# A change to a kernel

A Trainium2 kernel in raw Bass. Each change is traced through the code before it is run; then its result is given, and at the end why.

## The inputs

From the reference program:

~~~python
D_MODEL = 2048
BATCH = 1
SEQ = 256
DEPTH = 2
MEM_LEN = 256
N_EVEN = (DEPTH + 1) // 2
N_ODD = DEPTH // 2
WIDTH_A = D_MODEL // 2
WIDTH_B = D_MODEL // 2
POOL_WINDOWS = (2, 4, 8, 16)
N_POOL_GROUPS = len(POOL_WINDOWS)
POOL_GROUP = WIDTH_A // N_POOL_GROUPS
HGRN_HEAD_DIM = 128
HGRN_HEADS = WIDTH_B // HGRN_HEAD_DIM
HGRN_CHUNK = 32
SB_HEAD_DIM = 128
SB_HEADS = D_MODEL // SB_HEAD_DIM
SB_BLOCK = 128
XA_HEADS = 4
XA_HEAD_DIM = D_MODEL // XA_HEADS
EVEN_IN = 2 * WIDTH_A + 4 * WIDTH_B
ODD_IN = 4 * D_MODEL
EPS = 1e-6
kernel_name = 'hybrid_pool_hgrn2_stickbreak_block'
_drawn_inputs = setup_inputs
def setup_inputs(seed: int = 0) -> dict:
    key = jax.random.key(seed)
    ks = jax.random.split(key, 20)
    f32 = jnp.float32
    nrm = lambda k, shape, s: jax.random.normal(k, shape, f32) * s
    return {
        'x': nrm(ks[0], (BATCH, SEQ, D_MODEL), 1.0),
        'mem': nrm(ks[1], (BATCH, MEM_LEN, D_MODEL), 1.0),
        'norm_mix_g': 1.0 + nrm(ks[2], (DEPTH, D_MODEL), 0.02),
        'norm_xa_g': 1.0 + nrm(ks[3], (DEPTH, D_MODEL), 0.02),
        'norm_mem_g': 1.0 + nrm(ks[4], (DEPTH, D_MODEL), 0.02),
        'final_norm_g': 1.0 + nrm(ks[5], (D_MODEL,), 0.02),
        'w_in_even': nrm(ks[6], (N_EVEN, D_MODEL, EVEN_IN), D_MODEL ** -0.5),
        'pool_w': nrm(ks[7], (N_EVEN, N_POOL_GROUPS, POOL_GROUP, POOL_GROUP), POOL_GROUP ** -0.5),
        'pool_scale': 1.0 + nrm(ks[8], (N_EVEN, WIDTH_A), 0.02),
        'hgrn_lower_bounds': nrm(ks[9], (N_EVEN + 1, WIDTH_B), 0.1),
        'hgrn_norm_g': 1.0 + nrm(ks[10], (N_EVEN, WIDTH_B), 0.02),
        'w_out_even': nrm(ks[11], (N_EVEN, WIDTH_A + WIDTH_B, D_MODEL), (WIDTH_A + WIDTH_B) ** -0.5),
        'w_in_odd': nrm(ks[12], (N_ODD, D_MODEL, ODD_IN), D_MODEL ** -0.5),
        'w_out_odd': nrm(ks[13], (N_ODD, D_MODEL, D_MODEL), D_MODEL ** -0.5),
        'xa_wq': nrm(ks[14], (DEPTH, D_MODEL, D_MODEL), D_MODEL ** -0.5),
        'xa_wkv': nrm(ks[15], (DEPTH, D_MODEL, 2 * D_MODEL), D_MODEL ** -0.5),
        'xa_wo': nrm(ks[16], (DEPTH, D_MODEL, D_MODEL), D_MODEL ** -0.5),
    }
def setup_inputs(seed=0):
    import zlib
    import numpy as np
    out = dict(_drawn_inputs(seed))
    spreads = {}
    factors = {'norm_xa_g': 8.0,
     'norm_mem_g': 8.0,
     'final_norm_g': 2.742,
     'pool_scale': 8.0,
     'hgrn_norm_g': 7.436}
    for name, (base, spread) in spreads.items():
        noise = np.random.default_rng([zlib.crc32(name.encode()), seed]).standard_normal(out[name].shape)
        drawn = base * np.exp(spread * noise) if base else spread * noise
        out[name] = __import__('jax').numpy.asarray(drawn.astype(out[name].dtype))
    for name, factor in factors.items():
        out[name] = (out[name] * factor).astype(out[name].dtype)
    return out
~~~

## The kernel

This version passes the check below. Parts that the changes do not touch are left out, as marked.

~~~python
from contextlib import ExitStack
import concourse.bass as bass
from concourse import mybir
ALU = mybir.AluOpType
ACT = mybir.ActivationFunctionType
AX = mybir.AxisListType
F32 = mybir.dt.float32
F32R = mybir.dt.float32r
P = 128
D = 2048
S = 256
KT = D // P
CH = 256
NP = 4
KP = KT // NP
EPS = 1e-6
HC = 32
# ... lines 18 to 36 left out
C_KV0, C_POOL, C_GATE, C_HGRN, C_OUT0, C_XQ0, C_OX0 = 0, 16, 20, 24, 40, 48, 56
# ... lines 38 to 40 left out
def build(nc, x, mem, params, consts, inv_count, pool_w, w_in_even, w_out_even, w_in_odd, w_out_odd,
          xa_wq, xa_wkv, xa_wo, out, stop=None):
    with ExitStack() as ctx:
# ... lines 44 to 47 left out
        raw = sb("raw", [P, NP, KP, CH])
        wpair = sb("wpair", [P, KT, 2, CH], F32R)
        xpair = sb("xpair", [P, KT, 2, S], F32R)
        ypair = sb("ypair", [P, KT, 2, S], F32R)
        xT = sb("xT", [P, KT, S])
        xkT = sb("xkT", [P, KT, S])
# ... lines 54 to 59 left out
        tmp = sb("tmp", [P, 2, 2, S])
# ... lines 61 to 66 left out
        ps = ctx.enter_context(nc.psum_tensor("ps", [P, 8, 512], F32))
# ... lines 68 to 112 left out
        mem_in = [sem(f"mem_in{p}") for p in range(NP)]
        raw_in = [sem(f"raw_in{p}") for p in range(NP)]
        hi_ready = sem("hi_ready")
        lo_ready = sem("lo_ready")
        piece_done = sem("piece_done")
        evac_done = sem("evac_done")
        xpair_ready = sem("xpair_ready")
        ypair_ready = sem("ypair_ready")
        names = """squares_done diag_ready tr_done tr_hi xt_done eps_ready acc_ready acc_zero stats_done rs_raw rs_root rs_ready mem_keys mem_values
# ... lines 122 to 136 left out
        def _(sp):
            def load_chunk(c, w, col):
                for p in range(NP):
                    sp.wait_ge(lo_ready, c * 4 + (p + 1))
                    sp.dma_start(raw[:, p], w[:, KP * p:KP * (p + 1), bass.ds(col, CH)]).then_inc(raw_in[p], 16)
            def plain(c0, w, n_chunks, first=0):
                with sp.Fori(first, n_chunks // 2, 1) as it:
# ... lines 144 to 148 left out
            def load_memory(p):
                cols = slice(p * D // NP, (p + 1) * D // NP)
                sp.dma_start(xv[:, :, cols], mem_v[:, :, cols]).then_inc(mem_in[p], 16)
            def load_piece(c, p, w, col):
                sp.wait_ge(lo_ready, c * 4 + (p + 1))
                sp.dma_start(raw[:, p], w[:, KP * p:KP * (p + 1), col:col + CH]).then_inc(raw_in[p], 16)
            for p in range(NP):
# ... lines 156 to 160 left out
            for p in range(NP):
                cols = slice(p * D // NP, (p + 1) * D // NP)
# ... lines 163 to 165 left out
            plain(C_KV0, W_kv[0], 16, first=2)
# ... lines 167 to 170 left out
            plain(C_POOL, W_ine, 8)
# ... lines 172 to 178 left out
            for p in range(NP):
                load_memory(p)
            plain(C_KV1, W_kv[1], 16)
            with sp.Fori(0, 8, 1) as it:
                for j in range(4):
                    load_chunk(it * 4 + (C_SB + j), W_ino, it * CH + j * D)
            plain(C_OUT1, W_outo, 8)
            plain(C_XQ1, W_q[1], 8)
            plain(C_OX1, W_o[1], 8)
            for half in range(2):
                for r in range(2):
                    cols = slice(half * D // 2, (half + 1) * D // 2)
                    sp.wait_ge(fin_out[half][r], 2)
                    sp.dma_start(out[0, r * P:(r + 1) * P, cols], xv[:, r, cols]).then_inc(out_done, 16)
            sp.wait_ge(out_done, 64)
        @block.tensor
        def _(pe):
            mm, tr = nc.tensor.matmul, nc.tensor.transpose
            def piece(c, parity, p, operand, mode, ready=None):
                if p == 0:
                    pe.wait_ge(evac_done, c + 1)
                pe.wait_ge(lo_ready, c * 4 + (p + 5))
# ... lines 201 to 213 stand in the diff
                    piece(c, parity, p, operand, mode, ready)
                    for at, work in hooks:
                        if at == p:
                            work()
            def transposes(src, batches, landed, free):
                for b in batches:
                    landed(b)
                    if b >= 4:
                        pe.wait_ge(free[0], free[1] + b - 3)
                    for kk in range(2):
                        for r in range(2):
                            k = 2 * b + kk
                            last = tr(ps[:, 4 + b % 4, kk * S + r * P:kk * S + (r + 1) * P],
                                      src[:, r, k * P:(k + 1) * P], ident)
                    last.then_inc(s["tr_done"], 1)
            def spread_sums(n, free):
                pe.wait_ge(s["diag_ready"], n)
                pe.wait_ge(free[0], free[1])
                for r in range(2):
                    last = mm(ps[:, 7, r * P:(r + 1) * P], ones, diag[:, r, :], start=True, stop=True,
                              skip_group_check=True)
                last.then_inc(s["stats_done"], 1)
            def stats(n, columns=False):
                pe.wait_ge(s["acc_ready"], n)
                bank = ps[:, 7, :]
                last = mm(bank[:, 0:S], ones, acc[:, 0, :], start=True, stop=not columns, skip_group_check=True)
                for r in range(2 if columns else 0):
                    last = mm(bank[:, S + r:S + r + 1], acc[:, 0, r * P:(r + 1) * P], ones[:, 0:1],
                              start=False, stop=(r == 1), skip_group_check=True)
                last.then_inc(s["stats_done"], 1)
            def kv(c0, first=0, ready=None):
                with pe.Fori(first, 4, 1) as it:
                    for j in range(2):
                        chunk(it * 2 + (c0 + j), j, ypair, "T", ready if j == 0 else None)
                with pe.Fori(4, 8, 1) as it:
                    for j in range(2):
                        chunk(it * 2 + (c0 + j), j, ypair, "N")
            def out_stage(c0, ready, heads=None, hooks=(), last_hooks=()):
                if heads is None:
                    chunk(c0, 0, ypair, "T", ready, hooks)
                else:
                    attend(heads, XA_HEADS - 1, c0, ypair, ready, at=0)
                chunk(c0 + 1, 1, ypair, "T")
                with pe.Fori(1, 3 if last_hooks else 4, 1) as it:
                    for j in range(2):
                        chunk(it * 2 + (c0 + j), j, ypair, "T")
                if last_hooks:
                    chunk(c0 + 6, 0, ypair, "T")
                    chunk(c0 + 7, 1, ypair, "T", hooks=last_hooks)
            def attend(base, h, c, operand, ready, at):
                n = h + (base + 1)
                def scores():
                    pe.wait_ge(s["xa_q"], n * 2)
                    pe.wait_ge(ypair_ready, h * 2 + (40 if base else 16))
                    for r in range(2):
                        for k in range(4):
                            last = mm(ps[:, 4, r * S:(r + 1) * S], xq_q[:, k, r * P:(r + 1) * P],
                                      xkT[:, bass.ds(h * 4 + k, 1), :].rearrange("p a b -> p (a b)"),
                                      start=(k == 0), stop=(k == 3), skip_group_check=True)
                    last.then_inc(s["xa_scores"], 1)
                def turn():
# ... lines 275 to 279 left out
                def mix_values():
                    pe.wait_ge(s["xa_ptlo"], n)
                    pe.wait_ge(s["xa_vlo"], n)
                    for b in range(4):
                        for m in range(2):
                            for v_part, p_part in ((0, 0), (0, 1), (1, 0)):
                                last = mm(ps[:, 6 + b // 2, (b % 2) * S:(b % 2 + 1) * S],
# ... lines 287 to 290 left out
                            last.then_inc(s["xa_pv"], 1)
                chunk(c, 0, operand, "T", ready, ((at, scores), (at + 1, turn), (at + 2, mix_values)))
            def xq_stage(c0, base, x_ready, n_stats):
                chunk(c0, 0, xpair, "T", x_ready, hooks=((3, lambda: stats(n_stats)),))
                chunk(c0 + 1, 1, xpair, "T")
                with pe.Fori(1, XA_HEADS, 1) as it:
                    attend(base, it - 1, it * 2 + c0, xpair, None, at=1)
                    chunk(it * 2 + (c0 + 1), 1, xpair, "T")
            pe.nop().then_inc(piece_done, 4)
            pe.wait_ge(ident_in, 32)
            def mem_quarter(p):
                transposes(xv, range(2 * p, 2 * p + 2), lambda b: pe.wait_ge(mem_in[b // 2], 16), (ypair_ready, 0))
            mem_quarter(0)
            for p in range(NP):
                if p + 1 < NP:
                    mem_quarter(p + 1)
                piece(0, 0, p, ypair, "T", (ypair_ready, 0))
            chunk(1, 1, ypair, "T", hooks=((1, lambda: (
                pe.wait_ge(const_in, 16),
                spread_sums(1, (ypair_ready, 8)))),))
            chunk(2, 0, ypair, "T", hooks=((3, lambda: (
                pe.wait_ge(x_in, 64),
                pe.wait_ge(s["rs_raw"], 1),
                transposes(x_nat, range(0, 4), lambda b: None, None))),))
            chunk(3, 1, ypair, "T", hooks=((3, lambda: transposes(x_nat, range(4, 8), lambda b: None, (xpair_ready, 0))),))
            kv(C_KV0, first=2)
            for c in range(C_POOL, C_GATE):
                chunk(c, c % 2, xpair, "T", hooks=((3, lambda: spread_sums(2, (xpair_ready, 8))),) if c == C_POOL else ())
            def pool_product(g):
                def work():
                    pe.wait_ge(pool_in, 32)
                    pe.wait_ge(s["mixed_ready"], g + 1)
                    if g >= 2:
                        pe.wait_ge(s["pool_y"], 2 * (g - 1))
                    for b in range(2):
                        for t in range(2):
                            last = mm(ps[:, 4 + g % 2, b * S:(b + 1) * S], pool_wt[:, g, t, b * P:(b + 1) * P],
                                      pool_u[:, 2 * g + t, :], start=(t == 0), stop=(t == 1), skip_group_check=True)
                    last.then_inc(s["pool_mm"], 1)
                return work
            for g in range(4):
                chunk(C_GATE + g, g % 2, xpair, "T", hooks=((3, pool_product(g)),))
            def hgrn(it, pipelined):
                def key_transposes():
                    pe.wait_ge(s["hg_keys"], it + 1)
                    for a in range(4):
                        last = tr(ps[:, 4, a * P:(a + 1) * P], hg_ke[:, a // 2, (a % 2) * P:(a % 2 + 1) * P], ident)
                    last.then_inc(s["hg_ktr"], 1)
                def chunk_updates():
                    pe.wait_ge(s["hg_kcopy"], it + 1)
                    pe.wait_ge(s["hg_values"], it + 1)
                    for a in range(4):
                        h, t = a // 2, a % 2
                        for n in range(P // HC):
                            rows = slice(n * HC, (n + 1) * HC)
                            last = mm(ps[:, 4 + n, a * P:(a + 1) * P], hg_ken[rows, a, :],
                                      hg_i[rows, t, h * P:(h + 1) * P], start=True, stop=True,
                                      skip_group_check=True, tile_position=(n * HC, 0))
                    last.then_inc(s["hg_u"], 1)
                def intra_scores():
                    pe.wait_ge(s["hg_query"], it + 1)
                    pe.wait_ge(s["hg_state"], it * 14 + 14)
                    for a in range(4):
                        t = slice((a % 2) * P, (a % 2 + 1) * P)
                        last = mm(ps[:, 4, a * P:(a + 1) * P], hg_kt[:, a // 2, t], hg_q[:, a // 2, t],
# ... lines 356 to 358 left out
                chunk(c, 0, xpair, "T", hooks=hgrn_tail(it - 1, 1, 3) if pipelined else ())
                chunk(c + 1, 1, xpair, "N")
                chunk(c + 2, 0, xpair, "T", hooks=((2, key_transposes), (3, chunk_updates)))
                chunk(c + 3, 1, xpair, "T", hooks=((3, intra_scores),))
            def hgrn_tail(it, at, turn_at):
                def outputs():
                    pe.wait_ge(s["hg_scores_m"], it + 1)
                    for h in range(2):
                        for t in range(2):
                            a = 2 * h + t
                            mm(ps[:, 5, a * P:(a + 1) * P], hg_sc[:, a, :], hg_i[:, t, h * P:(h + 1) * P],
                               start=(a == 0), stop=False, skip_group_check=True)
                    for h in range(2):
                        for n in range(1, NHC):
                            a, band = 2 * h + n // 4, (n % 4) * HC
                            last = mm(ps[band:band + HC, 5, a * P:(a + 1) * P], hg_q[:, h, n * HC:(n + 1) * HC],
                                      hg_st[:, h, n - 1, :], start=False, stop=(h == 1 and n == NHC - 1),
                                      skip_group_check=True, tile_position=(0, band))
                    last.then_inc(s["hg_omm"], 1)
                def turn():
                    pe.wait_ge(s["hg_y0"], it + 1)
                    for a in range(4):
                        last = tr(ps[:, 6, a * P:(a + 1) * P], hg_on[:, a, :], ident)
                    last.then_inc(s["hg_otr"], 1)
                return ((at, outputs), (turn_at, turn))
            hgrn(0, False)
            with pe.Fori(1, 4, 1) as it:
                hgrn(it, True)
            out_stage(C_OUT0, (ypair_ready, 8), hooks=hgrn_tail(3, 0, 1))
            xq_stage(C_XQ0, 0, (xpair_ready, 8), 1)
            def mem1_quarter(p):
                return lambda: transposes(xv, range(2 * p, 2 * p + 2), lambda b: pe.wait_ge(mem_in[b // 2], 32),
                                          (ypair_ready, 24))
            out_stage(C_OX0, (ypair_ready, 16), heads=0, last_hooks=tuple((p, mem1_quarter(p)) for p in range(NP)))
            chunk(C_KV1, 0, ypair, "T", (ypair_ready, 24), hooks=((2, lambda: (
                pe.wait_ge(ypair_ready, 32),
                stats(2, columns=True))),))
            chunk(C_KV1 + 1, 1, ypair, "T")
            kv(C_KV1, first=1)
            with pe.Fori(0, 8, 1) as it:
                def logits():
                    pe.wait_ge(s["sb_kr"], it + 1)
                    for h in range(2):
                        mm(ps[:, 4 + h, 0:P], sb_q[:, h, 0:P], sb_k[:, h, 0:P],
                           start=True, stop=False, skip_group_check=True)
                        mm(ps[:, 4 + h, P:3 * P], sb_q[:, h, P:S], sb_k[:, h, :],
                           start=False, stop=True, skip_group_check=True).then_inc(s["sb_z"], 1)
                def turn():
                    for h in range(2):
                        pe.wait_ge(s["sb_am"], it * 2 + (h + 1))
                        for b in range(3):
                            last = tr(ps[:, 4 + h, b * P:(b + 1) * P], sb_a[:, h, b * P:(b + 1) * P], ident)
                        last.then_inc(s["sb_tr"], 1)
                def mix_values():
                    pe.wait_ge(s["sb_vr"], it + 1)
                    pe.wait_ge(s["sb_at"], it * 2 + 2)
                    for h in range(2):
                        v = slice(h * P, (h + 1) * P)
                        mm(ps[:, 6, h * S:(h + 1) * S], sb_v[:, 0, v], sb_at[:, h, 0:S],
                           start=(h == 0), stop=False, skip_group_check=True)
                        last = mm(ps[:, 6, h * S + P:(h + 1) * S], sb_v[:, 1, v], sb_at[:, h, S:S + P],
                                  start=False, stop=(h == 1), skip_group_check=True)
                    last.then_inc(s["sb_av"], 1)
                c = it * 4 + C_SB
                chunk(c, 0, xpair, "T", (xpair_ready, 16))
                chunk(c + 1, 1, xpair, "T")
                chunk(c + 2, 0, xpair, "N", hooks=((1, logits),))
                chunk(c + 3, 1, xpair, "T", hooks=((2, turn), (3, mix_values)))
            out_stage(C_OUT1, (ypair_ready, 32))
            xq_stage(C_XQ1, XA_HEADS, (xpair_ready, 24), 3)
# ... lines 429 to 434 left out
            pe.wait_ge(evac_done, C_END + 1)
# ... lines 436 to 439 left out
            pe.wait_ge(evac_done, C_END + 2)
            transpose_block(1, 2)
            pe.wait_ge(s["acc_ready"], 4)
            for n, part in enumerate((acc[:, 0:1], sq)):
                if n:
                    pe.wait_ge(s["x_sq"], 24 + 8)
                for r in range(2):
                    for b in range(1 + n):
                        last = mm(ps[:, 7, S + r:S + r + 1], part[:, b, r * P:(r + 1) * P], ones[:, 0:1],
# ... lines 449 to 452 left out
            pe.wait_ge(s["rs_raw"], 6)
            transpose_block(1, 3)
        @block.scalar
        def _(act):
            fn = nc.scalar.activation
            def split_hi(c, p):
                act.wait_ge(raw_in[p], c * 16 + 16)
                act.wait_ge(piece_done, c * 4 + (p + 1))
                fn(wpair[:, KP * p:KP * (p + 1), 0, :], raw[:, p], ACT.Copy).then_inc(hi_ready, 1)
            def slot(c, steps=(), convert=True):
                for p in range(NP):
                    if convert:
                        split_hi(c + 1, p)
                    for at, work in steps:
                        if at == p:
                            work()
            def rs_root(n, dst=rs, width=S + 2):
                act.wait_ge(s["rs_raw"], n)
                fn(dst[:, 0:width], dst[:, 0:width], ACT.Sqrt).then_inc(s["rs_root"], 1)
# ... lines 472 to 476 left out
            def transposed_x(batches):
                for b in batches:
                    act.wait_ge(s["tr_done"], 8 + b + 1)
                    fn(xT[:, 2 * b:2 * b + 2, :], ps[:, 4 + b % 4, :].rearrange("p (a b) -> p a b", a=2), ACT.Copy)
                    for kk in range(2):
                        last = fn(xpair[:, 2 * b + kk, 0, :], ps[:, 4 + b % 4, kk * S:(kk + 1) * S], ACT.Copy,
                                  scale=prm("mix0", 2 * b + kk, 1))
                    last.then_inc(s["tr_hi"], 1)
            def transposed_mem(gain, tr0, batches=range(8)):
                for b in batches:
                    act.wait_ge(s["tr_done"], tr0 + b + 1)
                    for kk in range(2):
                        last = fn(ypair[:, 2 * b + kk, 0, :], ps[:, 4 + b % 4, kk * S:(kk + 1) * S], ACT.Copy,
                                  scale=prm(gain, 2 * b + kk, 1))
                    last.then_inc(s["tr_hi"], 1)
            def out_stage(c0, heads=None, pair=True, steps=(), after=None):
                def hi(it, j):
                    def work():
                        act.wait_ge(s["xg_ready"], n_xg + it * 2 + (j + 1))
                        k = it * 4 + 2 * j
                        fn(xpair[:, bass.ds(k, 2), 0, :], out_xg, ACT.Copy).then_inc(s["xg_hi"], 1)
# ... lines 498 to 511 left out
            def attend(base, h, at):
# ... lines 513 to 525 left out
                def hi():
                    for b in range(2):
                        act.wait_ge(s["xa_pv"], n * 2 + (b - 1))
                        fn(ypair[:, bass.ds(h * 4 + 2 * b, 2), 0, :],
# ... lines 530 to 543 left out
            for p in range(NP):
# ... lines 545 to 554 left out
            with act.Fori(2, C_POOL // 2, 1) as it:
# ... lines 556 to 558 left out
            for c in range(C_POOL, C_GATE):
                slot(c, ((3, lambda: rs_root(2)),) if c == C_POOL else ())
            for g in range(4):
                def gate_sigmoid():
                    act.wait_ge(s["pool_g"], g + 1)
                    fn(pool_sig, tmp[:, g % 2], ACT.Sigmoid).then_inc(s["pool_sig_ready"], 1)
                    act.wait_ge(s["pool_y"], 2 * (g + 1))
                    fn(ypair[:, 2 * g:2 * g + 2, 0, :], tmp[:, g % 2], ACT.Copy).then_inc(s["y_hi"], 1)
                slot(C_GATE + g, ((3, gate_sigmoid),))
            def hgrn(it, pipelined):
# ... lines 569 to 585 left out
                def gate():
                    act.wait_ge(s["hg_gate"], it + 1)
                    fn(hg_sg, tmp[:, 1], ACT.Sigmoid).then_inc(s["hg_gsig"], 1)
# ... lines 589 to 593 left out
            def hgrn_tail(it, at, turn_at):
# ... lines 595 to 604 left out
                def output_hi():
                    act.wait_ge(s["hg_y1"], it + 1)
                    fn(ypair[:, bass.ds(it * 2 + 8, 2), 0, :], hg_o, ACT.Copy).then_inc(s["y_hi"], 1)
# ... lines 608 to 615 left out
            out_stage(C_OX0, heads=0, after=tuple((p, mem1_hi(p)) for p in range(NP)))
# ... lines 617 to 621 left out
            with act.Fori(0, 8, 1) as it:
# ... lines 623 to 641 left out
                def gate():
                    act.wait_ge(s["sb_gate"], it + 1)
                    fn(sb_sg, tmp[:, 1], ACT.Sigmoid).then_inc(s["sb_gsig"], 1)
                    act.wait_ge(s["sb_y"], it + 1)
                    fn(ypair[:, bass.ds(it * 2, 2), 0, :], tmp[:, 1], ACT.Copy).then_inc(s["y_hi"], 1)
# ... lines 647 to 653 left out
            def last_squares():
                act.wait_ge(s["xt_done"], 24 + 7)
                act.wait_ge(evac_done, C_END + 2)
                fn(sq[:], xT[:, KT - 2:KT, :], ACT.Square).then_inc(s["x_sq"], 1)
            out_stage(C_OX1, heads=XA_HEADS, pair=False, after=((3, last_squares),))
            act.wait_ge(s["rs_raw"], 6)
# ... lines 660 to 666 left out
                       scale=rs_col[:, r:r + 1]).then_inc(fin_out[half][r], 1)
        @block.vector
        def _(dve):
            v = nc.vector
            END = "end"
            def split_lo(c, p):
                dve.wait_ge(hi_ready, c * 4 + (p + 1))
                kp = slice(KP * p, KP * (p + 1))
                v.tensor_tensor(wpair[:, kp, 1, :], raw[:, p], wpair[:, kp, 0, :].bitcast(F32),
                                ALU.subtract).then_inc(lo_ready, 1)
            def slot(c, steps=(), convert=True):
                for p in range(NP):
                    for at, work in steps:
                        if at == END and p == NP - 1:
                            work()
                    if convert:
                        split_lo(c + 1, p)
                    for at, work in steps:
                        if at == p:
                            work()
            def take(c, parity, dst):
                dve.wait_ge(piece_done, c * 4 + 8)
                v.tensor_reduce(dst, ps[:, 2 * parity:2 * parity + 2, :].rearrange("p j (h n) -> p j n h", h=2),
                                AX.X, ALU.add).then_inc(evac_done, 1)
                dve.wait_ge(evac_done, c + 3)
            def rs_step(n, dst=rs, sums=None, columns=True):
                dve.wait_ge(s["stats_done"], n)
                width = S if sums is not None or not columns else S + 2
                full = S + 2 if columns else S
                if sums is not None:
                    v.tensor_scalar(dst[:, S:S + 2], sums, 1.0 / D, EPS, ALU.mult, ALU.add)
                v.tensor_scalar(dst[:, 0:width], ps[:, 7, 0:width], 1.0 / D, EPS, ALU.mult, ALU.add).then_inc(s["rs_raw"], 1)
                dve.wait_ge(s["rs_root"], n)
                v.reciprocal(dst[:, 0:full], dst[:, 0:full]).then_inc(s["rs_ready"], 1)
                dve.wait_ge(s["rs_ready"], n)
            def diagonal(n, sums):
                dve.wait_ge(s["squares_done"], 2 * n)
                if n > 1:
                    dve.wait_ge(s["stats_done"], n - 1)
                for r in range(2):
                    last = v.tensor_scalar(diag[:, r, :], ident, sums[:, r:r + 1], None, ALU.mult)
                last.then_inc(s["diag_ready"], 1)
            def transposed_lo(dst, gain, hi0, done, batches=range(8)):
                for b in batches:
                    dve.wait_ge(s["tr_hi"], hi0 + b + 1)
                    for kk in range(2):
                        k = 2 * b + kk
                        last = v.scalar_tensor_tensor(dst[:, k, 1, :], ps[:, 4 + b % 4, kk * S:(kk + 1) * S],
                                                      prm(gain, k, 1), dst[:, k, 0, :].bitcast(F32),
                                                      ALU.mult, ALU.subtract)
                    last.then_inc(done, 1)
            def keys(c0, it, j):
                def work():
                    take(it * 2 + (c0 + j), j, tmp[:, j])
                    v.tensor_tensor(xkT[:, bass.ds(it * 4 + 2 * j, 2), :], tmp[:, j], mrs_row2, ALU.mult).then_inc(s["mem_keys"], 1)
                return work
            def kv(c0, first):
                with dve.Fori(first, 4, 1) as it:
                    for j in range(2):
                        slot(it * 2 + (c0 + j), ((END, keys(c0, it, j)),))
                with dve.Fori(0, 4, 1) as it:
                    for j in range(2):
                        def values():
                            take(it * 2 + (c0 + 8 + j), j, tmp[:, j])
                            v.tensor_tensor(xv[:, :, bass.ds(it * (2 * CH) + j * CH, CH)], tmp[:, j], mrs_col2,
                                            ALU.mult).then_inc(s["mem_values"], 1)
                        slot(it * 2 + (c0 + 8 + j), ((END, values),))
            def attend(base, h, at):
                n = h + (base + 1)
                def softmax():
                    dve.wait_ge(s["xa_scores"], n)
                    v.tensor_reduce(xa_negmax, ps[:, 4, :].rearrange("p (a b) -> p a b", a=2), AX.X, ALU.max,
                                    negate=True).then_inc(s["xa_max"], 1)
                    dve.wait_ge(s["xa_exp"], n)
                    v.reciprocal(xa_rsum, xa_sum).then_inc(s["xa_rs"], 1)
                    dve.wait_ge(s["xa_rs"], n)
                    for r in range(2):
                        last = v.tensor_scalar(xq_e[:, r, :], xq_e[:, r, :], xa_rsum[:, r:r + 1], None, ALU.mult)
                    last.then_inc(s["xa_p"], 1)
                def lo():
                    for b in range(2):
                        dve.wait_ge(s["xa_hi"], n * 2 + (b - 1))
                        v.tensor_tensor(ypair[:, bass.ds(h * 4 + 2 * b, 2), 1, :],
                                        ps[:, 6 + b, :].rearrange("p (a b) -> p a b", a=2),
                                        ypair[:, bass.ds(h * 4 + 2 * b, 2), 0, :].bitcast(F32),
                                        ALU.subtract).then_inc(ypair_ready, 1)
                def values_lo():
                    dve.wait_ge(s["xa_vhi"], n)
                    v.tensor_tensor(xq_v[:, :, 1], xv[:, :, bass.ds(h * 512, 512)], xq_v[:, :, 0].bitcast(F32),
# ... lines 756 to 761 left out
            def xq_stage(c0, base, n_stats):
                def query(it, j):
                    def work():
                        take(it * 2 + (c0 + j), j, tmp[:, j])
                        v.scalar_tensor_tensor(xq_q[:, 2 * j:2 * j + 2, :], tmp[:, j], XA_SCALE, rs_row2,
# ... lines 767 to 769 left out
                slot(c0 + 1, ((END, query(0, 1)),))
                with dve.Fori(1, XA_HEADS, 1) as it:
                    slot(it * 2 + c0, attend(base, it - 1, at=1) + ((END, query(it, 0)),))
                    slot(it * 2 + (c0 + 1), ((END, query(it, 1)),))
            out_count = [0]
            def out_stage(c0, heads=None, pair=True, steps=(), after=None):
                n0 = out_count[0]
                out_count[0] += 8
                def residual(it, j):
                    def add_product():
# ... lines 780 to 782 left out
                        dve.wait_ge(piece_done, c * 4 + 8)
                        v.tensor_tensor(xT[:, blk, :], both[:, :, 0], xT[:, blk, :], ALU.add).then_inc(s["x_half"], 1)
                        dve.wait_ge(s["x_half"], n0 + it * 2 + (j + 1))
                        v.tensor_tensor(xT[:, blk, :], both[:, :, 1], xT[:, blk, :], ALU.add).then_inc(evac_done, 1)
                    def lo():
                        dve.wait_ge(s["xg_hi"], n0 + it * 2 + (j + 1))
                        v.tensor_tensor(xpair[:, bass.ds(it * 4 + 2 * j, 2), 1, :], out_xg,
                                        xpair[:, bass.ds(it * 4 + 2 * j, 2), 0, :].bitcast(F32),
                                        ALU.subtract).then_inc(xpair_ready, 1)
                    return ((END, add_product),) + (((3, lo),) if pair else ())
# ... lines 793 to 803 left out
            v.nop().then_inc(lo_ready, 4)
            v.nop().then_inc(evac_done, 2)
            dve.wait_ge(ident_in, 32)
            for p in range(NP):
                transposed_lo(ypair, "mem0", 0, ypair_ready, range(2 * p, 2 * p + 2))
                split_lo(0, p)
            slot(0, ((1, lambda: diagonal(1, mem_ss)), (3, lambda: rs_step(1, mrs, mem_ss)), (3, keys(0, 0, 0))))
            slot(1, ((END, keys(0, 0, 1)),))
            slot(2, ((END, keys(0, 1, 0)), (3, lambda: transposed_lo(xpair, "mix0", 8, xpair_ready, range(0, 4)))))
            slot(3, ((END, keys(0, 1, 1)), (3, lambda: transposed_lo(xpair, "mix0", 8, xpair_ready, range(4, 8)))))
# ... lines 814 to 817 left out
            kv(C_KV0, first=2)
            dve.wait_ge(s["lb_b"], 1)
            v.tensor_tensor(lb_t1, lb_t0, lb_t1, ALU.add).then_inc(s["lb_c"], 1)
# ... lines 821 to 825 left out
            v.tensor_scalar(oml, lb, -1.0, 1.0, ALU.mult, ALU.add).then_inc(s["lb_ready"], 1)
            for c in range(C_POOL, C_GATE):
                def pool_input():
                    b = 2 * (c - C_POOL)
                    take(c, c % 2, tmp[:, c % 2])
                    v.tensor_tensor(pool_u[:, b:b + 2, :], tmp[:, c % 2], rs_row2, ALU.mult).then_inc(s["prod_ready"], 1)
                    dve.wait_ge(s["prod_ready"], c - C_POOL + 1)
                    if c == C_POOL:
                        dve.wait_ge(s["cs_zero"], 1)
                    for k in range(b, b + 2):
                        last = v.tensor_tensor_scan(pool_cs[:, k, PAD:], ones[:, 0:1].to_broadcast([P, S]),
                                                    pool_u[:, k, :], 0.0, ALU.mult, ALU.add)
                    last.then_inc(s["cs_ready"], 1)
                if c == C_POOL:
                    slot(c, ((0, lambda: diagonal(2, x_ss)), (3, lambda: rs_step(2, rs, x_ss)), (3, pool_input)))
                else:
                    slot(c, ((END, pool_input),))
            for g in range(4):
                def pool_gate():
                    t = tmp[:, g % 2]
                    take(C_GATE + g, g % 2, t)
                    v.tensor_tensor(t, t, rs_row2, ALU.mult).then_inc(s["pool_g"], 1)
                def pool_output():
                    t = tmp[:, g % 2]
# ... lines 850 to 858 left out
                    v.tensor_tensor(ypair[:, 2 * g:2 * g + 2, 1, :], t, ypair[:, 2 * g:2 * g + 2, 0, :].bitcast(F32),
                                    ALU.subtract).then_inc(ypair_ready, 1)
                slot(C_GATE + g, ((END, pool_gate), (3, pool_output)))
            def hgrn(it, pipelined):
# ... lines 863 to 865 left out
                def logits():
                    take(c, 0, tmp[:, 0])
                    v.tensor_tensor(hg_k, tmp[:, 0], rs_row2, ALU.mult).then_inc(s["hg_logit"], 1)
                def forget():
# ... lines 870 to 872 left out
                    v.tensor_tensor(hg_k, hg_k, bc(lb[:, bass.ds(it * 2, 2)]), ALU.add).then_inc(s["hg_f1"], 1)
                def cumulate():
                    dve.wait_ge(s["hg_logf"], it + 1)
                    for h in range(2):
                        last = v.tensor_tensor_scan(hg_b[:, h, :], const("reset"), hg_ke[:, h, :], 0.0, ALU.mult, ALU.add)
                    last.then_inc(s["hg_bcum"], 1)
                    v.tensor_scalar(hg_k, hg_k, -1.0, 1.0, ALU.mult, ALU.add)
# ... lines 880 to 885 left out
                def keys():
                    dve.wait_ge(s["hg_kexp"], it + 1)
                    dve.wait_ge(s["hg_exps"], it + 1)
                    v.tensor_tensor(hg_kt, hg_kt, hg_k, ALU.mult)
                    v.tensor_tensor(hg_ke, hg_ke, hg_k, ALU.mult).then_inc(s["hg_keys"], 1)
                def values():
                    take(c + 1, 1, tmp[:, 1])
                    v.tensor_tensor(hg_i, tmp[:, 1], rs_col2, ALU.mult).then_inc(s["hg_values"], 1)
                def states():
                    dve.wait_ge(s["hg_u"], it + 1)
                    for n in range(NHC - 1):
                        for h in range(2):
# ... lines 898 to 904 left out
                            v.scalar_tensor_tensor(hg_st[:, h, n, :], hg_st[:, h, n - 1, :], hg_eb[:, h, at:at + 1], u,
                                                   ALU.mult, ALU.add).then_inc(s["hg_state"], 1)
                def queries():
                    take(c + 2, 0, tmp[:, 0])
                    v.tensor_tensor(hg_q, tmp[:, 0], rs_row2, ALU.mult).then_inc(s["prod_ready"], 1)
# ... lines 910 to 915 left out
                def gate():
                    take(c + 3, 1, tmp[:, 1])
                    v.tensor_tensor(tmp[:, 1], tmp[:, 1], rs_row2, ALU.mult).then_inc(s["hg_gate"], 1)
                slot(c, (hgrn_tail(it - 1, 1, 3) if pipelined else ()) + ((END, logits),))
                slot(c + 1, ((0, forget), (1, cumulate), (2, key_exponent), (END, values), (3, keys)))
                slot(c + 2, ((END, queries),))
                slot(c + 3, ((0, states), (END, gate), (3, mask_scores)))
            def hgrn_tail(it, at, turn_at):
# ... lines 924 to 927 left out
                def finish():
                    dve.wait_ge(s["hg_otr"], it + 1)
                    dve.wait_ge(s["hg_gg1"], it + 1)
                    v.tensor_tensor(hg_o, ps[:, 6, :].rearrange("p (a b) -> p a b", a=2), tmp[:, 1],
                                    ALU.mult).then_inc(s["hg_y1"], 1)
                    dve.wait_ge(s["y_hi"], it + 5)
                    v.tensor_tensor(ypair[:, bass.ds(it * 2 + 8, 2), 1, :], hg_o,
                                    ypair[:, bass.ds(it * 2 + 8, 2), 0, :].bitcast(F32), ALU.subtract).then_inc(ypair_ready, 1)
# ... lines 936 to 941 left out
            def mem1_lo(p):
                return lambda: transposed_lo(ypair, "mem1", 16, ypair_ready, range(2 * p, 2 * p + 2))
            out_stage(C_OX0, heads=0, after=tuple((p, mem1_lo(p)) for p in range(NP)))
            slot(C_KV1, ((3, lambda: rs_step(4)), (3, keys(C_KV1, 0, 0))))
            slot(C_KV1 + 1, ((END, keys(C_KV1, 0, 1)),))
            kv(C_KV1, first=1)
            with dve.Fori(0, 8, 1) as it:
                c = it * 4 + C_SB
                def queries():
                    take(c, 0, tmp[:, 0])
                    v.scalar_tensor_tensor(sb_q, tmp[:, 0], SB_SCALE, rs_row2, ALU.mult, ALU.mult).then_inc(s["sb_qr"], 1)
                def keys():
                    take(c + 1, 1, tmp[:, 1])
                    v.tensor_tensor(sb_k, tmp[:, 1], rs_row2, ALU.mult).then_inc(s["sb_kr"], 1)
                def softplus():
                    for h in range(2):
                        dve.wait_ge(s["sb_ln"], it * 2 + (h + 1))
                        v.scalar_tensor_tensor(sb_sp[:, h, :], ps[:, 4 + h, 0:3 * P], 0.0, sb_l[:, h, :],
                                               ALU.max, ALU.add).then_inc(s["sb_sp0"], 1)
# ... lines 961 to 963 left out
                def cumulate():
                    for h in range(2):
                        dve.wait_ge(s["sb_sp1"], it * 2 + (h + 1))
                        for first, last in ((0, P), (P, 3 * P)):
                            rev = slice(last - 1, first - 1 if first else None, -1)
                            ins = v.tensor_tensor_scan(sb_rc[:, h, rev], ones[:, 0:1].to_broadcast([P, last - first]),
                                                       sb_sp[:, h, rev], 0.0, ALU.mult, ALU.add)
# ... lines 971 to 980 left out
                def values():
                    take(c + 2, 0, tmp[:, 0])
                    v.tensor_tensor(sb_v, tmp[:, 0], rs_col2, ALU.mult).then_inc(s["sb_vr"], 1)
                def gate():
                    t = tmp[:, 1]
                    take(c + 3, 1, t)
                    v.tensor_tensor(t, t, rs_row2, ALU.mult).then_inc(s["sb_gate"], 1)
                def outputs():
                    t = tmp[:, 1]
# ... lines 990 to 995 left out
                    v.tensor_tensor(ypair[:, bass.ds(it * 2, 2), 1, :], t,
                                    ypair[:, bass.ds(it * 2, 2), 0, :].bitcast(F32), ALU.subtract).then_inc(ypair_ready, 1)
                slot(c, ((END, queries),))
                slot(c + 1, ((END, keys),))
                slot(c + 2, ((1, softplus), (2, cumulate), (END, values)))
                slot(c + 3, ((0, weights), (END, gate), (3, outputs)))
            out_stage(C_OUT1)
            xq_stage(C_XQ1, XA_HEADS, 5)
            def last_residual():
                dve.wait_ge(s["xg_ready"], 24 + 7)
                dve.wait_ge(evac_done, C_END + 2)
                for k in range(KT - 2, KT):
# ... lines 1008 to 1011 left out
            v.tensor_scalar(rs_col, ps[:, 7, S:S + 2], 1.0 / D, EPS, ALU.mult, ALU.add).then_inc(s["rs_raw"], 1)
# ... lines 1013 to 1022 left out
        def _(pool):
# ... lines 1024 to 1030 left out
            def add_squares(block_ap, it, n0, last=False):
                g.tensor_tensor(sq[:], block_ap, block_ap, ALU.mult).then_inc(s["x_sq"], 1)
                pool.wait_ge(s["x_sq"], it + (n0 + 1))
                ins = g.tensor_tensor(acc[:], acc[:], sq[:], ALU.add)
                return ins
            def out_stage(c0, gain, n_stats, n0, final=False, heads=None):
                zero_acc(n_stats)
                def residual(it, j):
                    i = it * 2 + j
                    blk = bass.ds(it * 4 + 2 * j, 2)
                    pool.wait_ge(evac_done, it * 2 + (c0 + j + 3))
                    o, _ = PARAMS[gain]
                    gb = par[:, bass.ds(it * 4 + (2 * j + o), 2)].unsqueeze(2).to_broadcast([P, 2, S])
                    dst = xkT[:, blk, :] if final else out_xg
                    g.tensor_tensor(dst, xT[:, blk, :], gb, ALU.mult).then_inc(s["xg_ready"], 1)
# ... lines 1046 to 1055 left out
                g.tensor_tensor(acc[:, 0, :], acc[:, 0, :], acc[:, 1, :], ALU.add).then_inc(s["acc_ready"], 1)
# ... lines 1057 to 1071 left out
            with pool.Fori(0, 4, 1) as it:
                pool.wait_ge(s["hg_gsig"], it + 1)
                g.tensor_tensor(tmp[:, 1], tmp[:, 1], hg_sg, ALU.mult).then_inc(s["hg_gg0"], 1)
                pool.wait_ge(s["hg_gg0"], it + 1)
                o, _ = PARAMS["hgrn_g"]
                g.tensor_tensor(tmp[:, 1], tmp[:, 1], par[:, bass.ds(it * 2 + o, 2)].unsqueeze(2).to_broadcast([P, 2, S]),
# ... lines 1078 to 1097 left out
def kernel(**inputs):
# ... lines 1099 to 1103 left out
    def columns(v):
        return v.reshape(-1, P).T
    rows = {
# ... lines 1107 to 1111 left out
    arrays = {
        "x": a["x"], "mem": a["mem"],
        "params": np.ascontiguousarray(np.concatenate([columns(rows[n]) for n in PARAMS], 1)),
# ... lines 1115 to 1124 left out
~~~

## The check

Each version is built for the chip and then run in the instruction-level simulator with its race detector on. The run must end, and the outputs must be finite and agree with the reference within bounds. A version can fail by a data race, a semaphore race, a deadlock, NaN or inf, wrong values, a read of memory that it has not written, or a refusal by the build. The simulator fills memory that was never written with NaN and refuses most reads of bytes that still belong to an earlier tile.

## Change 1, to the kernel above

~~~diff
--- before.py
+++ after.py
@@ -201,13 +201,18 @@
                 if ready is not None:
                     pe.wait_ge(ready[0], ready[1] + 2 * (p + 1))
                 still, move = (wpair, operand) if mode == "T" else (operand, wpair)
+                halves = [slice(h * P // 2, (h + 1) * P // 2) for h in range(2)]
                 for k in range(KP * p, KP * (p + 1)):
-                    for j in range(2):
-                        mm(ps[:, 2 * parity + j, :], still[:, k, 0, j * P:(j + 1) * P],
-                           move[:, k].rearrange("p h n -> p (h n)"), start=(k == 0), stop=False)
-                    for j in range(2):
-                        last = mm(ps[:, 2 * parity + j, S:2 * S], still[:, k, 1, j * P:(j + 1) * P], move[:, k, 0],
-                                  start=False, stop=(k == KT - 1))
+                    for n in range(4):
+                        j, h = n % 2, (n % 2) ^ (n // 2)
+                        mm(ps[:, 2 * parity + j, :], still[halves[h], k, 0, j * P:(j + 1) * P],
+                           move[halves[h], k].rearrange("p h n -> p (h n)"), start=(k == 0 and n < 2), stop=False,
+                           tile_position=(h * P // 2, 0))
+                    for n in range(4):
+                        j, h = n % 2, (n % 2) ^ (n // 2)
+                        last = mm(ps[:, 2 * parity + j, S:2 * S], still[halves[h], k, 1, j * P:(j + 1) * P],
+                                  move[halves[h], k, 0], start=False, stop=(k == KT - 1 and n >= 2),
+                                  tile_position=(h * P // 2, 0))
                 last.then_inc(piece_done, 1)
             def chunk(c, parity, operand, mode, ready=None, hooks=()):
                 for p in range(NP):
~~~

### Trace

1. The diff is one hunk inside `piece`.
- A new `halves` list holds `slice(0, 64)` and `slice(64, 128)` over partitions.
- The first inner loop becomes four matmuls, 512 columns each, into `ps[:, 2 * parity + j, :]`. Operands are `still[halves[h], k, 0, ...]` and `move[halves[h], k]`, with `tile_position=(h * P // 2, 0)` and `start` limited to `n < 2`.
- The second inner loop becomes four matmuls, 256 columns each, into columns S to 2S of the same banks. They use the low part `still[..., 1, ...]` and the high part of `move`, and `stop` is limited to `n >= 2`.
- `last.then_inc(piece_done, 1)` stays. Buffers touched are `wpair`, `xpair` or `ypair`, and PSUM banks 0 to 3.

2. The index formula, by hand, `j, h = n % 2, (n % 2) ^ (n // 2)`: n=0 gives (0, 0), n=1 gives (1, 1), n=2 gives (0, 1), n=3 gives (1, 0). Each bank therefore gets both halves of the contraction exactly once per loop. With `P // 2` = 64, the two products over rows 0..63 and 64..127 sum to the old K=128 product. `h * P // 2` parses as (h*128)//2, so 0 and 64. The arithmetic sum is complete in both modes, since "T" and "N" only swap which operand is stationary and both have 128 partitions.

3. Are the operands legal? Both start at partition 0 or 64 and span 64 partitions. The row position 0 or 64 equals their start partition. The output starts at partition 0, matching column position 0, and M is 128. Output is 512 fp32, exactly one 2 KiB bank. The unchanged `hg_ken[rows, a, :]` product already gives `tile_position=(n * HC, 0)` without a separate size. The new operands are F32R, and the printed lines do not show the dtype of `hg_ken`, so the builder's treatment of F32R at a row position is not settled by them. No stated rule is broken.

4. Are the accumulate flags right? At k=0, parity 0: n=0 starts bank 0 and n=1 starts bank 1, both over 512 columns and four quadrants. Then n=2 adds to bank 0 and n=3 to bank 1. The low loop adds to columns 256..511, whose bits are set. At k=7 all starts are False, so everything adds. At k=15, the low loop's n=2 closes bank 0 and n=3 closes bank 1. No second start clears a partial sum, provided the writes land in program order.

5. Semaphores: `piece_done` still gets one increment per piece, so 4 per chunk, and `take` waits for `c * 4 + 8` with the initial 4 from the `nop`. The final instruction is n=3, on bank 1, row tile 0. Does it cover n=2, on bank 0, row tile 64? The Trainium skill's TensorE page says matmuls start and end in program order even when tiles overlap, so the one increment on the last is sound. The waits on `evac_done`, `lo_ready` and `ready` precede all new reads as before. `wpair` reuse by ScalarE is guarded by the same `piece_done` value.

6. Do two row tiles write one bank at the same time? For parity 0, k=0 the stream is:
- high n=0: bank 0, row 0
- high n=1: bank 1, row 64
- high n=2: bank 0, row 64
- high n=3: bank 1, row 0
- low n=0: bank 0, row 0
- low n=1: bank 1, row 64
- low n=2: bank 0, row 64
- low n=3: bank 1, row 0

Neighbours n=0 and n=1 use different banks, which looks arranged to avoid the clash.

7. The next pair on one bank is n=0 (row 0) and n=2 (row 64). What orders them? n=2 follows n=1 on row tile 64, and n=0 occupies row tile 0. No semaphore lies between them, because the only increment is after the whole piece. Program order gives start order and end order, but n=2 may start while n=0 still drains its last columns: a drain of about 128 cycles overlaps the next fill, and n=0 began only about 4 ns ahead of n=1. The alternation thus spaces the two but does not exclude overlap.

8. The same holds later: high n=2 (bank 0, row 64) is followed by low n=0 (bank 0, row 0), and high n=3 (bank 1, row 0) by low n=1 (bank 1, row 64). Across k, low n=2 at k=7 (bank 0, row 64) meets high n=0 at k=8 (bank 0, row 0). Every bank sees row-tile switches in every k, in every chunk, from `piece(0, 0, 0, ...)` on.

9. The PSUM page of the Trainium skill states that different row tiles cannot access the same bank at the same time, that software must synchronise them, and that two such writes into one bank and quadrant raise the collision error, with silently wrong sums at tiny widths. Here the outputs cover all four quadrants and 256 or 512 columns. Queue order is what orders two ordinary TensorE writes; across row tiles it does not suffice.

10. The rest of the kernel as contrast: `chunk_updates` uses row tiles n=0..3 but writes `ps[:, 4 + n, ...]`, one bank per row tile. The column-tiled `outputs` product writes bank 5 from bands at `(0, band)`, where row position is always 0 and the contraction is full. Neither puts two row tiles in one bank without a wait. The new code is the only place that does.

11. Does anything at the seam with hooks matter? After a piece, hooks such as `scores` write bank 4 with full-array matmuls, while `piece` writes banks 0 to 3, so those are disjoint banks. No fault is added there.

12. Weighing: indices, flags, counts and operand legality close. The remaining access is two row tiles accumulating into one bank with nothing but queue order between, met in the first k of the first piece and on every schedule. A detector that judges ordering should report it as a PSUM conflict before any output is compared. The residual chance of passing is that matmul order, kept in start and end, is accepted as enough. The forecast is a race on PSUM.

Verdict before the run: it fails with a data race (chance of passing: 17 in 100).

### Result

The version failed with a data race.

~~~text
PsumBankConflict: PSUM bank conflict (core 0): PE WRITE(ps) and the earlier PE WRITE(ps) both use PSUM bank 0, partitions 0-31, and nothing orders them: the earlier instruction is PE instruction #17 and engine PE is only synchronized with PE instructions through #8. PSUM collision: two Tensor Engine matmuls from different row tiles (stationary operands at SBUF partitions 0 and 64, tiling mode 64x128) write the same PSUM bank quadrant (partitions 0-127 and 0-127) without ordering. The PE array runs different row tiles of one tiling mode concurrently; on trn2 this is NRT error 1004 (PSUM_COLLISION) at 4 or more fp32 columns per matmul and silently wrong sums at 1-2 columns.
Prior Instruction I-1179 :  PE Matmult wait:S[ypair_ready]>=2 out=[dt.float32@ps_set:[[4096, 128], [1, 512]]] in=[dt.float32r@ypair_set:[[8192, 64], [1, 512]], dt.float32r@wpair_set:[[8192, 64], [1, 128]]] start_tensor_calc=True stop_tensor_calc=False tile_size=(64, 128) tile_position=(0, 0) 
Current Instruction I-1181 :  PE Matmult out=[dt.float32@ps_set:[[4096, 128], [1, 512]]] in=[dt.float32r@ypair_set+524288:[[8192, 64], [1, 512]], dt.float32r@wpair_set+524288:[[8192, 64], [1, 128]]] start_tensor_calc=False stop_tensor_calc=False tile_size=(64, 128) tile_position=(64, 0) 
~~~

## Trying a fix

Step 7 already found this fault: Prior I-1179 is high n=0, tile_position=(0, 0), and Current I-1181 is high n=2, tile_position=(64, 0), both on PSUM bank 0. PE is synchronized only through #8, before #17. Here every row-tile switch on a bank needs a completion wait or an explicit drain.

~~~diff
--- before.py
+++ after.py
@@ -116,4 +116,5 @@
         lo_ready = sem("lo_ready")
         piece_done = sem("piece_done")
+        row_done = sem("row_done")
         evac_done = sem("evac_done")
         xpair_ready = sem("xpair_ready")
@@ -203,16 +204,19 @@
                 still, move = (wpair, operand) if mode == "T" else (operand, wpair)
                 halves = [slice(h * P // 2, (h + 1) * P // 2) for h in range(2)]
-                for k in range(KP * p, KP * (p + 1)):
-                    for n in range(4):
-                        j, h = n % 2, (n % 2) ^ (n // 2)
-                        mm(ps[:, 2 * parity + j, :], still[halves[h], k, 0, j * P:(j + 1) * P],
-                           move[halves[h], k].rearrange("p h n -> p (h n)"), start=(k == 0 and n < 2), stop=False,
-                           tile_position=(h * P // 2, 0))
-                    for n in range(4):
-                        j, h = n % 2, (n % 2) ^ (n // 2)
-                        last = mm(ps[:, 2 * parity + j, S:2 * S], still[halves[h], k, 1, j * P:(j + 1) * P],
-                                  move[halves[h], k, 0], start=False, stop=(k == KT - 1 and n >= 2),
-                                  tile_position=(h * P // 2, 0))
-                last.then_inc(piece_done, 1)
+                for swap in range(2):
+                    if swap:
+                        pe.wait_ge(row_done, c * 4 + (p + 5))
+                    for k in range(KP * p, KP * (p + 1)):
+                        for j in range(2):
+                            h = j ^ swap ^ (p % 2)
+                            mm(ps[:, 2 * parity + j, :], still[halves[h], k, 0, j * P:(j + 1) * P],
+                               move[halves[h], k].rearrange("p h n -> p (h n)"), start=(k == 0 and swap == 0),
+                               stop=False, tile_position=(h * P // 2, 0))
+                        for j in range(2):
+                            h = j ^ swap ^ (p % 2)
+                            last = mm(ps[:, 2 * parity + j, S:2 * S], still[halves[h], k, 1, j * P:(j + 1) * P],
+                                      move[halves[h], k, 0], start=False, stop=(k == KT - 1 and swap == 1),
+                                      tile_position=(h * P // 2, 0))
+                    last.then_inc(piece_done if swap else row_done, 1)
             def chunk(c, parity, operand, mode, ready=None, hooks=()):
                 for p in range(NP):
@@ -303,4 +307,5 @@
                     chunk(it * 2 + (c0 + 1), 1, xpair, "T")
             pe.nop().then_inc(piece_done, 4)
+            pe.nop().then_inc(row_done, 4)
             pe.wait_ge(ident_in, 32)
             def mem_quarter(p):
~~~

Each piece switches row tiles once per bank, behind a wait on the first pass's last matmul. Reversing the order for odd p keeps each bank's row tile across pieces. The count is 4 from the nop plus c * 4 + p + 1, matching c * 4 + (p + 5). Remaining risks are the extra semaphore and how the detector credits one increment to both row tiles; in-order completion makes a pass likely. Chance of passing: 84 in 100.

The patched version passed the check.

The pass confirms that the detector accepts one `row_done` increment, on a pass's last matmul, as covering both row tiles. It also confirms that the version with the added semaphore builds. It proves nothing on a chip, where the patched version was not run. The patch cures the fault and keeps the 64-row split. It gives up overlap across the wait, where each bank's second pass also waits for the other bank's first.

## Why change 1 failed

The deciding rule is in the message and in the Trainium skill's PSUM page: row tiles run concurrently, may not access one bank at once, and software must keep them apart. Before the change, each product in `piece` spanned all 128 rows, so a bank never changed row tile and queue order was enough.

A chip would be harmed as well: the PSUM page measured error 1004 at 4 or more fp32 columns, and these writes have 256 or 512. This kernel on a chip is not run.

The trace in hindsight. The forecast was right. Steps 6, 7 and 9 decided it and hold: the issue order, the pair that the message prints, and the rule across row tiles. The claim in step 10 that "The new code is the only place that does" covers only printed code, since some TensorE lines are left out. The doubt in step 3 about F32R at a row position is settled for the build: both printed matmuls take float32r operands with tile_size (64, 128), and the patched version, which keeps them, passes.

To carry over. When a change splits a contraction over TensorE row tiles, list the bank and row position of each matmul in issue order. Program order and a single final increment do not make it safe for two row tiles to write one bank. Either put a completion wait or an explicit drain at each switch, with the matmuls grouped so that switches are few, or give each row tile its own bank and check who else uses the added banks.
